# A change to a kernel

A Trainium2 kernel in Tile for eight cores. Each change is traced through the code before it is run; then its result is given, and at the end why.

## The inputs

From the reference program:

~~~python
D_MODEL = 1024
BATCH = 1
SEQ = 256
DEPTH = 2
D_MIX = D_MODEL
SB_WIDTH = D_MIX // 2
CONV_WIDTH = D_MIX - SB_WIDTH
SB_HEAD_DIM = 64
SB_HEADS = SB_WIDTH // SB_HEAD_DIM
CONV_K = 3
Q_BLOCK = 128
D_FF = 7 * D_MODEL // 2
N_EXPERTS = 8
TOP_K = 2
D_PLE = 256
N_DENSE = (DEPTH + 1) // 2
N_MOE = DEPTH // 2
D_IN_PROJ = 3 * SB_WIDTH + 3 * CONV_WIDTH
EPS = 1e-6
kernel_name = "hybrid_stickbreak_shortconv_moe_ple"
_drawn_inputs = setup_float32
def setup_float32(seed: int = 0) -> dict:
    key = jax.random.key(0)
    ks = jax.random.split(key, 24)
    def nrm(k, shape, scale):
        return jax.random.normal(k, shape, jnp.float32) * scale
    def gain(k, shape):
        return 1.0 + 0.02 * jax.random.normal(k, shape, jnp.float32)
    return {
        "x": nrm(ks[0], (BATCH, SEQ, D_MODEL), 1.0),
        "p": nrm(ks[1], (DEPTH, BATCH, SEQ, D_PLE), 1.0),
        "mix_norm_g": gain(ks[2], (DEPTH, D_MODEL)),
        "w_in": nrm(ks[3], (DEPTH, D_MODEL, D_IN_PROJ), D_MODEL ** -0.5),
        "q_norm_g": gain(ks[4], (DEPTH, SB_HEAD_DIM)),
        "k_norm_g": gain(ks[5], (DEPTH, SB_HEAD_DIM)),
        "conv_w": nrm(ks[6], (DEPTH, CONV_K, CONV_WIDTH), CONV_K ** -0.5),
        "conv_b": nrm(ks[7], (DEPTH, CONV_WIDTH), 0.02),
        "attn_out_g": gain(ks[8], (DEPTH, SB_WIDTH)),
        "conv_out_g": gain(ks[9], (DEPTH, CONV_WIDTH)),
        "w_o": nrm(ks[10], (DEPTH, D_MIX, D_MODEL), D_MIX ** -0.5),
        "ffn_norm_g": gain(ks[11], (DEPTH, D_MODEL)),
        "dense_w1": nrm(ks[12], (N_DENSE, D_MODEL, D_FF), D_MODEL ** -0.5),
        "dense_w3": nrm(ks[13], (N_DENSE, D_MODEL, D_FF), D_MODEL ** -0.5),
        "dense_w2": nrm(ks[14], (N_DENSE, D_FF, D_MODEL), D_FF ** -0.5),
        "router_w": nrm(ks[15], (N_MOE, D_MODEL, N_EXPERTS), D_MODEL ** -0.5),
        "moe_w1": nrm(ks[16], (N_MOE, N_EXPERTS, D_MODEL, D_FF), D_MODEL ** -0.5),
        "moe_w3": nrm(ks[17], (N_MOE, N_EXPERTS, D_MODEL, D_FF), D_MODEL ** -0.5),
        "moe_w2": nrm(ks[18], (N_MOE, N_EXPERTS, D_FF, D_MODEL), D_FF ** -0.5),
        "ple_norm_g": gain(ks[19], (DEPTH, D_MODEL)),
        "ple_gate_w": nrm(ks[20], (DEPTH, D_MODEL, D_MODEL), D_MODEL ** -0.5),
        "ple_proj_w": nrm(ks[21], (DEPTH, D_PLE, D_MODEL), D_PLE ** -0.5),
    }
def setup_float32(seed=0):
    import zlib
    import numpy as np
    out = dict(_drawn_inputs(seed))
    spreads = {}
    factors = {'q_norm_g': 3.925,
     'k_norm_g': 7.594,
     'attn_out_g': 2.98,
     'conv_out_g': 2.71,
     'ple_norm_g': 29.512,
     'ffn_norm_g': 3.111}
    for name, (base, spread) in spreads.items():
        noise = np.random.default_rng([zlib.crc32(name.encode()), seed]).standard_normal(out[name].shape)
        drawn = base * np.exp(spread * noise) if base else spread * noise
        out[name] = __import__('jax').numpy.asarray(drawn.astype(out[name].dtype))
    for name, factor in factors.items():
        out[name] = (out[name] * factor).astype(out[name].dtype)
    return out
def setup_inputs():
    return {k: jnp.asarray(v).astype(jnp.bfloat16) for k, v in setup_float32(0).items()}
~~~

## The kernel

This version passes the check below. Parts that the changes do not touch are left out, as marked.

~~~python
from concourse import mybir
import concourse.bass as bass
AX = ("core_a", "core_b", "hbm")
BF = mybir.dt.bfloat16
F16 = mybir.dt.float16
F32 = mybir.dt.float32
F32R = mybir.dt.float32r
U32 = mybir.dt.uint32
I32 = mybir.dt.int32
AF = mybir.ActivationFunctionType
ALU = mybir.AluOpType
EPS = 1e-6
# ... lines 13 to 30 left out
def kernel(tc, ins, outs):
    nc = tc.nc
    V, S, T, P = nc.vector, nc.scalar, nc.tensor, nc.gpsimd
    from contextlib import ExitStack
    with ExitStack() as es:
        cst = es.enter_context(tc.sbuf_pool(name="cst", bufs=1))
        tmp = es.enter_context(tc.sbuf_pool(name="tmp", bufs=1))
        ring = es.enter_context(tc.sbuf_pool(name="ring", bufs=NR))
        early_es = ExitStack()
        early = early_es.enter_context(tc.sbuf_pool(name="early", bufs=1))
        psp = es.enter_context(tc.psum_pool(name="psp", bufs=2))
        def pA(shape=(128, 512), dt=F32):
            return psp.tile(list(shape), dt, name="pA")
        def pB(shape=(128, 512), dt=F32):
            return psp.tile(list(shape), dt, name="pB")
        def pS(shape=(128, 512), dt=F32):
            return psp.tile(list(shape), dt, name="pS")
# ... lines 48 to 51 left out
        def table(name, after=()):
            t = S.preload_act_table_set(name)
            for a in after:
                tc.add_manual_dep(t.ins, a.ins.name, NOSYNC, reason="table")
            es.enter_context(tc.issue_after(t.ins))
        ET = mybir.EngineType
        es.enter_context(tc.manual_schedule(engines={ET.PE, ET.Activation, ET.DVE}))
        table("natural_log_exp_and_others")
        mxd = cst.tile([128, 2, 8, 128], F16, name="mxd")
        h1d = cst.tile([128, 2, 8, 128], F16, name="h1d")
# ... lines 62 to 75 stand in the diff
        def exchange(dst, src, **kw):
            s = cc.sems[semi[0]]
            semi[0] += 1
            inc = cc.remote_dma_broadcast_einops(dst, src, remote_sem=s, **kw)
            cc.wait_inc(s, inc, acquire=[dst])
        def allgather(dst, src):
            exchange(dst, src, repeat="R p f -> S p R f")
        def alltoall(dst, src):
            exchange(dst, src, rearrange="R p S f -> S p R f")
        pend = []
        mark_t = cst.tile([128, 1], F32, name="mark_t")
        def window(n):
            if not n:
                return
            trig = cc.last_trigger
            m = P.memset(mark_t[:], 0.0)
            tc.add_manual_dep(m.ins, trig.ins.name, NOSYNC, reason="window")
            for _ in range(n):
                if pend:
                    i = pend.pop(0)()
                    tc.add_manual_dep(i.ins, m.ins.name, SYNC, reason="window")
# ... lines 97 to 102 stand in the diff
        D2 = P.dma_start
        L(out=xt[:, 0, :], in_=xr[:, 0, :])
        L(out=xt[:, 1, :], in_=xr[:, 1, :])
        pid_sp = nc.sync.partition_id()
        nc.scalar.dma_start(out=G[0:16, :], in_=ins["mix_norm_g"].rearrange("l (j p) -> (l j) p", p=128))
        win = [early.tile([128, 8, 6, 64], BF, name=f"win{l}") for l in range(2)]
        def win_loads(l):
            v = ins["w_in"][l].rearrange("(j p) (s n) -> p j s n", p=128, s=6)
            return [
                (lambda slot=slot, seg=seg: L(out=win[l][:, :, slot, :], in_=v[:, :, seg, bass.ds(pid_sp * 64, 64)]))
                for slot, seg in ((0, 0), (1, 3), (2, 1), (3, 4), (4, 2), (5, 5))
            ]
        for f in win_loads(0):
            f()
        xo = early.tile([128, 2, 128], BF, name="xo")
        L(out=xo[:], in_=xr[:, :, bass.ds(pid_sp * 128, 128)])
        D2(out=G[64:66, 0:64], in_=ins["q_norm_g"][:, :])
        D2(out=G[66:68, 0:64], in_=ins["k_norm_g"][:, :])
        D2(out=G[64:70, 64:128], in_=ins["conv_w"].rearrange("l i c -> (l i) c"))
# ... lines 122 to 129 stand in the diff
            return [
                lambda: L(out=wo[l][0:64], in_=ins["w_o"][l, 0:512].rearrange("(r p) n -> p r n", p=64)),
                lambda: L(out=wo[l][64:128], in_=ins["w_o"][l, 512:1024].rearrange("(r p) n -> p r n", p=64)),
            ]
        def gw_loads(l):
            return [lambda: L(out=gw[l][:], in_=ins["ple_gate_w"][l].rearrange("(j p) n -> p j n", p=128))]
        for f in wo_loads(0):
            f()
        dw1 = ring.tile([128, 4096], BF, name="wk")
        dw3 = ring.tile([128, 4096], BF, name="wk")
        dw2 = ring.tile([128, 4096], BF, name="wk")
        w1v = dw1[:, 0:3584].rearrange("p (j f) -> p j f", j=8)
        w3v = dw3[:, 0:3584].rearrange("p (j f) -> p j f", j=8)
        w2v = dw2[0:112].rearrange("p (k n) -> p k n", k=4)
        for t, nm in ((w1v, "dense_w1"), (w3v, "dense_w3")):
            v = ins[nm][0].rearrange("(j p) f -> p j f", p=128)
# ... lines 146 to 165 stand in the diff
        def moe_load(nm, g, hh):
            def go():
                if hh == 0:
                    k = len(mw)
                    mw[nm, g] = (late2[0] if NR <= k < NR + NL else ring).tile([128, 4096], BF, name="wk")
                t = mw[nm, g]
                if nm == "moe_w2":
                    o = t[:].rearrange("p (k n) -> p k n", k=4)[:, hh * 2 : hh * 2 + 2]
                    i = ins[nm][0, 0, g * 512 : g * 512 + 512].rearrange("(k p) n -> p k n", p=128)[:, hh * 2 : hh * 2 + 2]
                else:
                    o = t[:].rearrange("p (j f) -> p j f", j=8)[:, hh * 4 : hh * 4 + 4]
                    i = ins[nm][0, 0].rearrange("(j p) f -> p j f", p=128)[:, hh * 4 : hh * 4 + 4, g * 512 : g * 512 + 512]
                return L(out=o, in_=i)
# ... lines 179 to 182 left out
        idb = cst.tile([128, 128], BF, name="idb")
        V.tensor_scalar(out=idb[:], in0=d[:], scalar1=0.0, scalar2=None, op0=ALU.is_equal)
        onb = cst.tile([128, 128], BF, name="onb")
        V.memset(onb[:], 1.0)
        epsc = cst.tile([128, 1], F32, name="epsc")
        V.memset(epsc[:], EPS)
        on32 = cst.tile([128, 64], F32, name="on32")
# ... lines 190 to 192 left out
        GT = cst.tile([128, 72], F32, name="GT")
        warm0 = pW((128, 128))
        for _ in range(14):
            T.matmul(warm0[:], onb[:], onb[:], start=True, stop=True)
        xT = early.tile([128, 2, 8, 128], F16, name="xT")
        sqx = tmp.tile([128, 2, 8, 128], BF, name="sq")
        for b in range(2):
            for h in range(2):
                hs = slice(h * 4, h * 4 + 4)
# ... lines 202 to 210 left out
        for _ in range(8):
            T.matmul(warm0[:], onb[:], onb[:], start=True, stop=True)
        idh = cst.tile([128, 128], F16, name="idh")
# ... lines 214 to 218 left out
        ngm = cst.tile([128, 2, 128], BF, name="ngm")
        P.memset(ngm[:, 0], 0.0)
        P.tensor_scalar(out=ngm[:, 1], in0=d[:], scalar1=0.0, scalar2=-1e30, op0=ALU.is_le, op1=ALU.mult)
        tris = cst.tile([128, 128], BF, name="tris")
        P.tensor_scalar(out=tris[:], in0=d[:], scalar1=0.0, scalar2=None, op0=ALU.is_gt)
        ng32 = cst.tile([128, 128], F32, name="ng32")
        P.memset(ng32[:], -1.0)
        obd = cst.tile([128, 128], BF, name="obd")
        P.memset(obd[:], 0.0)
        P.memset(obd[0:64, 0:64], 1.0)
        P.memset(obd[64:128, 64:128], 1.0)
        mhalf = cst.tile([128, 2], F32, name="mhalf")
        P.memset(mhalf[:], -0.5)
        io8 = cst.tile([128, 8], F32, name="io8")
# ... lines 233 to 245 stand in the diff
                V.tensor_scalar(out=t3[:, j].bitcast(F16), in0=t3[:, j], scalar1=GT[:, col + j : col + j + 1], scalar2=None, op0=ALU.mult)
        def scale_win(l, js):
            for j in js:
                w = win[l][:, j].rearrange("p s n -> p (s n)")
                V.tensor_scalar(out=w.bitcast(F16), in0=w, scalar1=GT[:, l * 8 + j : l * 8 + j + 1], scalar2=None, op0=ALU.mult)
        def squares(src, b):
            sq = sqt[0]
            V.tensor_tensor(out=sq[:, b, 0:3], in0=src[:, b, 0:3], in1=src[:, b, 0:3], op=ALU.mult)
            S.activation(sq[:, b, 5:8], src[:, b, 5:8], AF.Square)
            V.tensor_tensor(out=sq[:, b, 3:5], in0=src[:, b, 3:5], in1=src[:, b, 3:5], op=ALU.mult)
        sqt = [None]
        def new_sq():
            sqt[0] = tmp.tile([128, 2, 8, 128], BF, name="sq")
            return sqt[0]
        JS = (0, 1, 2, 5, 6, 7, 3, 4)
        def warm(n, ps=None):
            if ps is None:
                ps = pW((128, 128))
            for _ in range(n):
                T.matmul(ps[:, 0:128], onb[:], onb[:], start=True, stop=True)
        def colsum(ps, sq, b, ones):
            for i, j in enumerate(JS):
                T.matmul(ps, ones, sq[:, b, j], start=(i == 0), stop=(i == 7))
        def rsq(out, in_, scale, lnt=None):
            t = out if lnt is None else lnt
            S.activation(t, in_, AF.Ln, bias=epsc[0 : out.shape[0]], scale=scale)
            return S.activation(out, t, AF.Exp, scale=-0.5)
        hres = [None]
        hres[0] = early.tile([128, 2, 128], F32, name="hresx")
        def own_x():
            ps = pS((128, 2, 128), BF)
# ... lines 277 to 282 stand in the diff
        hi = slice(64, 128)
        lo = slice(0, 64)
        def mix(l, hT, sq, hooks):
            w = win[l]
            for b in range(2):
                if sq is None:
                    sq = new_sq()
                if l:
                    squares(hT, b)
            def hook(name):
                for f in hooks.get(name, ()):
                    f()
            def W(m, j):
                t = w[:, j, 2 * m : 2 * m + 2, :].rearrange("p a n -> p (a n)")
                return t.bitcast(F16) if l else t
            pq = [pA((128, 2, 128)) for b in range(2)]
# ... lines 299 to 425 stand in the diff
            o = [pA((128, 128)) for b in range(2)]
            scr = pW((128, 128))
            r = early.tile([128, 2, 128], F16, name="rm")
            lnt = early.tile([128, 2, 128], F32, name="lnm")
            ms = early.tile([128, 2, 8, 128], F16, name="big")
            for b in range(2):
                squares(mxd, b)
            for f in hooks:
                f()
            for b in range(2):
                colsum(s[b][:], sq, b, obd[:])
                rsq(r[:, b], s[b][:], 1.0 / 512, lnt[:, b])
# ... lines 438 to 462 stand in the diff
            def second(k, b):
                for m in range(8):
                    T.matmul(o[b * 2 + m // 4][:, m % 4], w2v[:, k, m * 128 : m * 128 + 128], a[0:112, k, b], start=(k == 0 and m % 4 == 0), stop=(k == 3), skip_group_check=True)
# ... lines 466 to 472 stand in the diff
                V.tensor_tensor(out=u1[0:112], in0=y[0:112, 0], in1=r[0:112], op=ALU.mult)
                sg = early.tile([128, 2, 128], F32, name="sg", bufs=2)
                last[:] = [S.activation(sg[0:112], u1[0:112], AF.Silu)]
                u3 = early.tile([128, 2, 128], F32, name="u3", bufs=2)
                V.tensor_tensor(out=u3[0:112], in0=y[0:112, 1], in1=r[0:112], op=ALU.mult)
                V.tensor_tensor(out=a[0:112, f], in0=u3[0:112], in1=sg[0:112], op=ALU.mult)
                for g in hooks.get(f, ()):
# ... lines 480 to 495 stand in the diff
            for b in range(2):
                second(0, b)
            y3 = pA((128, 2, 2, 128))
            for b in range(2):
                first(3, y3, b)
            act(2, y2)
# ... lines 502 to 506 left out
            table("natural_log_exp_and_others", last)
            for b in range(2):
                second(3, b)
                V.tensor_copy(pay[:, b, 0:4], o[b * 2][:])
                S.copy(pay[:, b, 4:8], o[b * 2 + 1][:])
                alltoall(ffd[:, b], pay[:, b])
        def ple_pT(l):
            ps = pS((128, 2, 2, 128), BF)
            for b in range(2):
                for k in range(2):
                    T.transpose(ps[:, k, b], pt[:, l, b, k * 128 : k * 128 + 128], idb[:])
            pT = early.tile([128, 2, 2, 128], BF, name="pT")
            V.tensor_copy(pT[:], ps[:])
            return pT
        pp0 = early.tile([128, 2, 128], F32, name="pp0")
        pp1 = cst.tile([128, 2, 128], F32, name="pp1")
        def ple_proj0():
            pT = ple_pT(0)
# ... lines 525 to 531 stand in the diff
            for b in range(2):
                for k in range(2):
                    T.matmul(ps[:, b], pT[:, k, b], pw[:, 1, k], start=(k == 0), stop=(k == 1))
            V.tensor_scalar(out=pp1[:], in0=ps[:], scalar1=0.5, scalar2=None, op0=ALU.mult)
        mix(
            0,
            xT,
# ... lines 539 to 562 stand in the diff
                3: [lambda: scale_rows(gw[0], 32)],
            }
        )
        ple_proj0()
        warm(8)
        ps = [pS((128, 128)) for b in range(2)]
        h2 = early.tile([128, 2, 128], F32, name="h2r")
        pay = tmp.tile([128, 2, 128], F16, name="hpay")
        for b in range(2):
            for j in range(8):
                T.matmul(ps[b][:], idh[:], ffd[:, b, j], start=(j == 0), stop=(j == 7))
            V.tensor_tensor(out=pay[:, b], in0=ps[b][:], in1=h1[:, b], op=ALU.add)
            allgather(h2d[:, b], pay[:, b])
        for b in range(2):
            V.tensor_tensor(out=h2[:, b], in0=ps[b][:], in1=h1[:, b], op=ALU.add)
# ... lines 578 to 620 stand in the diff
        for b in range(2):
            ps = pS((128, 128))
            lg = pB((128, 9))
            T.transpose(ps[:], hg[:, b], idf[:])
            T.matmul(lg[:, 0:8], hg[:, b], rw32[:], start=True, stop=True)
            T.matmul(lg[:, 8:9], hs[:, b], on32[:, 0:1], start=True, stop=True)
            S.copy(pay1[:, b, 0:64].bitcast(F16), ps[:])
            V.tensor_copy(pay1[:, b, 64:73], lg[:])
            allgather(tkd[:, b], pay1[:, b])
        early_es.close()
        late = es.enter_context(tc.sbuf_pool(name="late", bufs=1, reuse_waits="tile"))
        late2.append(es.enter_context(tc.sbuf_pool(name="late2", bufs=NL, reuse_waits="tile")))
        window(60)
        ps = pA((128, 2, 128))
        for b in range(2):
# ... lines 636 to 642 stand in the diff
        V.tensor_reduce(out=red[:], in_=tkd[:, :, :, 64:73].rearrange("p b r e -> p b e r"), axis=mybir.AxisListType.X, op=ALU.add)
        rt = small([128, 2], "rt")
        rsq(rt[:], red[:, :, 8], 1.0 / 1024)
        mxv = small([128, 2, 8], "mxv")
        for b in range(2):
            V.max(mxv[:, b], red[:, b, 0:8])
        mkb = small([128, 2, 8], "mkb", BF)
        V.tensor_tensor(out=mkb[:], in0=red[:, :, 0:8], in1=mxv[:, :, 1:2].broadcast_to([128, 2, 8]), op=ALU.is_ge)
        ps = pS((128, 2, 8))
        T.matmul(ps[:, 0], tris[:], mkb[:, 0], start=True, stop=True)
        T.matmul(ps[:, 1], tris[:], mkb[:, 1], start=True, stop=False)
        T.matmul(ps[:, 1], onb[:], mkb[:, 0], start=False, stop=True)
        warm(8)
        sr = small([128, 2, 8], "sr")
        V.tensor_tensor(out=sr[:], in0=mkb[:], in1=rt[:].unsqueeze(2).broadcast_to([128, 2, 8]), op=ALU.mult)
        own = small([128, 2, 2], "own")
        V.tensor_copy(own[:, 1, :].unsqueeze(2), sr[:, :, bass.ds(pid_v, 1)])
        V.tensor_copy(own[:, 0, :].unsqueeze(2), ps[:, :, bass.ds(pid_v, 1)])
# ... lines 661 to 663 left out
        pos = small([128, 2, 8], "pos")
        V.tensor_copy(pos[:], ps[:])
        g2 = small([128, 2, 2], "g2")
# ... lines 667 to 673 stand in the diff
            for j in range(4):
                for b in range(2):
                    T.matmul(ps[:, j], tkd[:, b, q * 4 + j, 0:64].bitcast(F16), sel[:, b], start=(b == 0), stop=(b == 1))
# ... lines 677 to 683 stand in the diff
        cm = late.tile([128, 8, 2, C], F16, name="cm")
        combT = late.tile([128, 8, 2, 128], F16, name="combT")
        def down(g, h):
# ... lines 687 to 689 left out
        for g in range(7):
            y = [pA((128, 4, C)), pB((128, 4, C))]
            for yi, nm in ((0, "moe_w1"), (1, "moe_w3")):
                w = mw[nm, g][:].rearrange("p (j f) -> p j f", j=8)
                for f in range(4):
                    for j in range(8):
                        T.matmul(y[yi][:, f], w[:, j, f * 128 : f * 128 + 128], X[:, j], start=(j == 0), stop=(j == 7))
# ... lines 697 to 758 left out
        def finish_layer(main):
# ... lines 760 to 762 left out
            pay = tmp.tile([128, 2, 128], F16, name="hpay")
# ... lines 764 to 776 left out
            sq = new_sq()
            g = pA((128, 2, 128))
            ssq = pS((128, 2))
            r = small([128, 2], "rt")
            sg = tmp.tile([128, 2, 128], F32, name="sgp")
# ... lines 782 to 856 left out
        with tc.If(fullest > C):
            y2 = late.tile([128, 8, 2, 128], F16, name="y2")
            z2 = V.memset(y2[:], 0.0)
            for st in stores:
                tc.add_manual_dep(z2.ins, st.ins.name, SYNC, reason="the output buffer is received into again")
# ... lines 862 to 868 left out
~~~

## The check

Each version is built for the chip and then run in the instruction-level simulator with its race detector on. The run must end, and the outputs must be finite and agree with the reference within bounds. A version can fail by a data race, a semaphore race, a deadlock, NaN or inf, wrong values, a read of memory that it has not written, or a refusal by the build. The simulator fills memory that was never written with NaN and refuses most reads of bytes that still belong to an earlier tile. Tile gives a tile its slot at its first write; tiles of one tag take their slots in the order in which the code first writes them, while other ready work may be reordered; a deadlock over slots is found when the kernel is built.

## Change 1, to the kernel above

~~~diff
--- before.py
+++ after.py
@@ -62,14 +62,15 @@
         ffd = cst.tile([128, 2, 8, 128], F16, name="ffd")
         h2d = cst.tile([128, 2, 8, 128], F16, name="h2d")
         h3d = h1d
+        ssd = cst.tile([128, 8, 2], F32, name="ssd")
         tkd = cst.tile([128, 2, 8, 80], F32, name="tkd")
         yyd = ffd[:, 0]
         oud = mxd[:].bitcast(BF)
         cc = es.enter_context(
             tc.collective(
                 replica_groups=[list(range(8))],
-                shared_outs=[t[:] for t in (mxd, h1d, ffd, h2d, tkd)],
-                sems=25,
+                shared_outs=[t[:] for t in (mxd, h1d, ssd, ffd, h2d, tkd)],
+                sems=26,
             )
         )
         semi = [0]
@@ -97,6 +98,7 @@
         pid_v = nc.vector.partition_id()
         G = cst.tile([72, 128], BF, name="G")
         V.memset(G[:], 0.0)
+        G2 = cst.tile([32, 128], BF, name="G2")
         xt = early.tile([128, 2, 1024], BF, name="xt")
         xr = ins["x"][0].rearrange("(b p) d -> p b d", p=128)
         L = nc.sync.dma_start
@@ -122,8 +124,8 @@
         D2(out=G[70:72, 64:128], in_=ins["conv_b"][:, :])
         D2(out=G[48:64, 0:64], in_=ins["attn_out_g"].rearrange("l (r p) -> (l r) p", p=64))
         D2(out=G[48:64, 64:128], in_=ins["conv_out_g"].rearrange("l (r p) -> (l r) p", p=64))
-        D2(out=G[16:32, :], in_=ins["ffn_norm_g"].rearrange("l (j p) -> (l j) p", p=128))
-        D2(out=G[32:48, :], in_=ins["ple_norm_g"].rearrange("l (j p) -> (l j) p", p=128))
+        D2(out=G2[0:16, :], in_=ins["ffn_norm_g"].rearrange("l (j p) -> (l j) p", p=128))
+        D2(out=G2[16:32, :], in_=ins["ple_norm_g"].rearrange("l (j p) -> (l j) p", p=128))
         wo = [early.tile([128, 8, 128], BF, name=f"wo{l}") for l in range(2)]
         gw = [(cst if l else early).tile([128, 8, 128], BF, name=f"gw{l}") for l in range(2)]
         def wo_loads(l):
@@ -146,20 +148,16 @@
             for hh in range(2):
                 L(out=t[:, hh * 4 : hh * 4 + 4], in_=v[:, hh * 4 : hh * 4 + 4])
         v = ins["dense_w2"][0].rearrange("(k p) n -> p k n", p=112)
-        L(out=w2v[:, 0:2], in_=v[:, 0:2])
-        for f in win_loads(1)[0:3]:
-            f()
-        pend.append(lambda: L(out=w2v[:, 2:4], in_=v[:, 2:4]))
+        pend += [lambda h=h: L(out=w2v[:, h * 2 : h * 2 + 2], in_=v[:, h * 2 : h * 2 + 2]) for h in range(2)]
         pw = early.tile([128, 2, 2, 128], BF, name="pw")
         pt = early.tile([128, 2, 2, 256], BF, name="pt")
         rw = cst.tile([128, 8], BF, name="rw")
-        pend += gw_loads(0)
         def p_loads(l):
             return [
                 lambda: L(out=pw[:, l], in_=ins["ple_proj_w"][l].rearrange("(k p) n -> p k n", p=128)),
                 lambda: L(out=pt[:, l], in_=ins["p"][l, 0].rearrange("(b p) d -> p b d", p=128)),
             ]
-        pend += p_loads(0) + p_loads(1) + win_loads(1)[3:6]
+        pend += p_loads(0) + p_loads(1) + gw_loads(0) + win_loads(1)
         pend += wo_loads(1) + [lambda: L(out=rw[:], in_=ins["router_w"][0])] + gw_loads(1)
         mw = {}
         late2 = []
@@ -233,13 +231,18 @@
         P.iota(io8[:], [[1, 8]], base=0, channel_multiplier=0, allow_small_or_imprecise_dtypes=True)
         ioc = cst.tile([128, C], F16, name="ioc")
         P.iota(ioc[:], [[1, C]], base=0, channel_multiplier=0, allow_small_or_imprecise_dtypes=True)
-        gown = cst.tile([128, 1], F32, name="gown")
+        gown = cst.tile([128, 2], F32, name="gown")
         def gains():
             gps = pB((128, 72), BF)
             T.transpose(gps[:], G[:], idb[0:72, 0:72])
-            V.tensor_copy(GT[:, 16:72], gps[:, 16:72])
+            V.tensor_copy(GT[:, 48:72], gps[:, 48:72])
             V.tensor_scalar(out=GT[0:64, 64:66], in0=GT[0:64, 64:66], scalar1=0.125, scalar2=None, op0=ALU.mult)
-            V.tensor_copy(gown[:], GT[:, bass.ds(pid_v + 24, 1)])
+        def gains2():
+            gps = pB((128, 32), BF)
+            T.transpose(gps[:], G2[:], idb[0:32, 0:32])
+            V.tensor_copy(GT[:, 16:48], gps[:])
+            V.tensor_copy(gown[:, 0:1], GT[:, bass.ds(pid_v + 16, 1)])
+            V.tensor_copy(gown[:, 1:2], GT[:, bass.ds(pid_v + 24, 1)])
             V.tensor_scalar(out=GT[:, 40:48], in0=GT[:, 40:48], scalar1=16.0, scalar2=None, op0=ALU.mult)
         def scale_rows(t3, col, js=range(8)):
             for j in js:
@@ -277,6 +280,9 @@
             for b in range(2):
                 T.transpose(ps[:, b], xo[:, b], idb[:])
             S.copy(hres[0][:], ps[:])
+        hxg = early.tile([128, 2, 128], F32, name="tt")
+        def scale_x():
+            V.tensor_scalar(out=hxg[:], in0=hres[0][:], scalar1=gown[:, 0:1], scalar2=None, op0=ALU.mult)
         cu = [early.tile([128, 2 + 256], F32, name=f"cu{l}") for l in range(2)]
         for l in range(2):
             P.memset(cu[l][:, 0:2], 0.0)
@@ -299,127 +305,183 @@
             ssq = [pS((128, 128)) for b in range(2)]
             scr = pW((128, 128))
             p3 = pW((128, 2, 128))
-            sqk, v1, lnr, r, r2, pk, rq, qn, kn, z, aa, nn, ww = ([None, None] for _ in range(13))
+            sqk, v1, lnr, pk, rq, qn, kn, z, aa, nn, ww = ([None, None] for _ in range(11))
+            r = early.tile([128, 2, 128], F32, name="r")
+            r2 = early.tile([128, 2, 128], F32, name="r2")
+            ur = early.tile([128, 2, 128], F32, name="ur")
+            tt = early.tile([128, 2, 128], F32, name="tt")
+            pay = early.tile([128, 2, 128], F16, name="mpay")
+            cw = 64 + 3 * l
+            for b in range(2):
+                sqk[b] = early.tile([64, 2, 128], F32R, name=f"sqk{b}")
+                v1[b] = early.tile([64, 128], F32, name=f"v1{b}")
+                rq[b] = early.tile([64, 2, 128], F32, name=f"rq{b}")
+                lnr[b] = early.tile([128, 128], F32, name=f"lnr{b}")
+                aa[b] = early.tile([128, 2, 128], F32, name=f"aa{b}")
             def proj(b, m):
                 for j in range(8):
                     T.matmul(pq[b][:, m], W(m, j), hT[:, b, j], start=(j == 0), stop=(j == 7))
-                if m:
-                    sqk[b] = early.tile([64, 2, 128], F32R, name=f"sqk{b}")
-                    S.activation(sqk[b][:], pq[b][lo], AF.Square)
-            def sums(b):
-                colsum(ssq[b][:], sq, b, onb[:])
-                v1[b] = early.tile([64, 128], F32, name=f"v1{b}")
-                V.tensor_scalar(out=v1[b][:], in0=ssq[b][lo], scalar1=EPS / 1024, scalar2=EPS * EPS, op0=ALU.mult, op1=ALU.add)
+            def proj3(b):
+                for j in range(8):
+                    T.matmul(p3[:, b], W(2, j), hT[:, b, j], start=(j == 0), stop=(j == 7))
             def qk_sums(b):
                 pk[b] = pB((64, 2, 128))
                 T.matmul(pk[b][:], on32r[:], sqk[b][:], start=True, stop=True)
-                rq[b] = early.tile([64, 2, 128], F32, name=f"rq{b}")
-                V.scalar_tensor_tensor(out=rq[b][:], in0=pk[b][:], scalar=1.0 / 64, in1=v1[b][:].unsqueeze(1).broadcast_to([64, 2, 128]), op0=ALU.mult, op1=ALU.add)
-                rsq(rq[b][:], rq[b][:], 1.0)
-            def proj3(b):
-                for j in range(8):
-                    T.matmul(p3[:, b], W(2, j), hT[:, b, j], start=(j == 0), stop=(j == 7))
-            def token_r(b):
-                lnr[b] = early.tile([128, 128], F32, name=f"lnr{b}")
-                S.activation(lnr[b][:], ssq[b][:], AF.Ln, bias=epsc[:], scale=1.0 / 1024)
-                S.activation(r[:, b], lnr[b][:], AF.Exp, scale=-0.5)
-                S.activation(r2[hi, b], lnr[b][hi], AF.Exp, scale=-1.0)
-            def qk(b):
-                kn[b] = early.tile([64, 128], F32, name=f"kn{b}")
-                V.scalar_tensor_tensor(out=kn[b][:], in0=pq[b][lo, 1], scalar=GT[lo, 66 + l : 67 + l], in1=rq[b][:, 1], op0=ALU.mult, op1=ALU.mult)
-                qn[b] = early.tile([64, 128], F32, name=f"qn{b}")
-                V.scalar_tensor_tensor(out=qn[b][:], in0=pq[b][lo, 0], scalar=GT[lo, 64 + l : 65 + l], in1=rq[b][:, 0], op0=ALU.mult, op1=ALU.mult)
+            def logits(b):
                 z[b] = pB((128, 2, 128))
                 T.matmul(z[b][:, 0 : b + 1], idb[:], ngm[:, 1 - b : 2], start=True, stop=False)
                 for kb in range(b + 1):
                     T.matmul(z[b][:, kb], kn[kb][:], qn[b][:], start=False, stop=(kb == b))
-            r = early.tile([128, 2, 128], F32, name="r")
-            r2 = early.tile([128, 2, 128], F32, name="r2")
-            if l == 0:
-                for b in range(2):
-                    proj(b, 0)
-                sums(0)
-                for b in range(2):
-                    proj(b, 1)
-                sums(1)
-                for b in range(2):
-                    qk_sums(b)
-                hook("gains")
-            else:
-                for b in range(2):
-                    for m in range(2):
-                        proj(b, m)
-                for b in range(2):
-                    sums(b)
-                    qk_sums(b)
-            for b in range(2):
-                lnr[b] = early.tile([128, 128], F32, name=f"lnr{b}")
-                aa[b] = early.tile([128, 2, 128], F32, name=f"aa{b}")
-            S.activation(lnr[0][:], ssq[0][:], AF.Ln, bias=epsc[:], scale=1.0 / 1024)
-            proj3(0)
-            qk(0)
-            hook("dve_a")
-            proj3(1)
-            qk(1)
-            S.activation(r[:, 0], lnr[0][:], AF.Exp, scale=-0.5)
-            S.activation(aa[0][:, 0], z[0][:, 0], AF.Abs)
-            S.activation(r2[hi, 0], lnr[0][hi], AF.Exp, scale=-1.0)
-            S.activation(aa[0][:, 0], aa[0][:, 0], AF.Exp, scale=-1.0)
-            S.activation(lnr[1][:], ssq[1][:], AF.Ln, bias=epsc[:], scale=1.0 / 1024)
-            S.activation(aa[0][:, 0], aa[0][:, 0], AF.Ln, bias=1.0)
-            S.activation(aa[1][:], z[1][:], AF.Abs)
-            S.activation(r[:, 1], lnr[1][:], AF.Exp, scale=-0.5)
-            S.activation(aa[1][:], aa[1][:], AF.Exp, scale=-1.0)
-            S.activation(r2[hi, 1], lnr[1][hi], AF.Exp, scale=-1.0)
-            S.activation(aa[1][:], aa[1][:], AF.Ln, bias=1.0)
-            def soft(b):
-                nk = b + 1
-                nn[b] = early.tile([128, 2, 128], F32, name=f"nn{b}")
-                V.scalar_tensor_tensor(out=nn[b][:, 0:nk], in0=z[b][:, 0:nk], scalar=0.0, in1=aa[b][:, 0:nk], op0=ALU.max, op1=ALU.add)
+            def later(b):
                 if b:
                     T.matmul(z[b][:, 0:2], trin[:], nn[b][:], start=False, stop=False, skip_group_check=True)
                     T.matmul(z[b][:, 0], ng32[:], nn[b][:, 1], start=False, stop=True, skip_group_check=True)
                 else:
                     T.matmul(z[b][:, 0], trin[:], nn[b][:, 0], start=False, stop=True, skip_group_check=True)
+            def a_sqk(b):
+                S.activation(sqk[b][:], pq[b][lo], AF.Square)
+            def a_lnr(b):
+                S.activation(lnr[b][:], ssq[b][:], AF.Ln, bias=epsc[:], scale=1.0 / 1024)
+            def a_r(b):
+                S.activation(r[:, b], lnr[b][:], AF.Exp, scale=-0.5)
+            def a_r2(b):
+                S.activation(r2[hi, b], lnr[b][hi], AF.Exp, scale=-1.0)
+            def a_rq1(b):
+                S.activation(rq[b][:], rq[b][:], AF.Ln, bias=epsc[0:64], scale=1.0)
+            def a_rq2(b):
+                S.activation(rq[b][:], rq[b][:], AF.Exp, scale=-0.5)
+            def a_soft(b, i):
+                t = aa[b][:, 0 : b + 1]
+                if i == 0:
+                    S.activation(t, z[b][:, 0 : b + 1], AF.Abs)
+                elif i == 1:
+                    S.activation(t, t, AF.Exp, scale=-1.0)
+                else:
+                    S.activation(t, t, AF.Ln, bias=1.0)
+            def a_w(b):
                 ww[b] = early.tile([128, 2, 128], F16, name=f"ww{b}")
-                S.activation(ww[b][:, 0:nk], z[b][:, 0:nk], AF.Exp)
+                S.activation(ww[b][:, 0 : b + 1], z[b][:, 0 : b + 1], AF.Exp)
+            def d_v1(b):
+                V.tensor_scalar(out=v1[b][:], in0=ssq[b][lo], scalar1=EPS / 1024, scalar2=EPS * EPS, op0=ALU.mult, op1=ALU.add)
+            def d_rq(b):
+                V.scalar_tensor_tensor(out=rq[b][:], in0=pk[b][:], scalar=1.0 / 64, in1=v1[b][:].unsqueeze(1).broadcast_to([64, 2, 128]), op0=ALU.mult, op1=ALU.add)
+            def d_qk(b):
+                kn[b] = early.tile([64, 128], F32, name=f"kn{b}")
+                V.scalar_tensor_tensor(out=kn[b][:], in0=pq[b][lo, 1], scalar=GT[lo, 66 + l : 67 + l], in1=rq[b][:, 1], op0=ALU.mult, op1=ALU.mult)
+                qn[b] = early.tile([64, 128], F32, name=f"qn{b}")
+                V.scalar_tensor_tensor(out=qn[b][:], in0=pq[b][lo, 0], scalar=GT[lo, 64 + l : 65 + l], in1=rq[b][:, 0], op0=ALU.mult, op1=ALU.mult)
+            def d_nn(b):
+                nk = b + 1
+                nn[b] = early.tile([128, 2, 128], F32, name=f"nn{b}")
+                V.scalar_tensor_tensor(out=nn[b][:, 0:nk], in0=z[b][:, 0:nk], scalar=0.0, in1=aa[b][:, 0:nk], op0=ALU.max, op1=ALU.add)
+            def d_ur(b):
+                V.tensor_tensor(out=ur[hi, b], in0=pq[b][hi, 0], in1=r2[hi, b], op=ALU.mult)
+            def d_cu(b):
+                V.tensor_tensor(out=cu[l][hi, 2 + b * 128 : 130 + b * 128], in0=pq[b][hi, 1], in1=ur[hi, b], op=ALU.mult)
+            def d_conv(b, i):
+                c = cu[l][hi, b * 128 + 2 - i : b * 128 + 130 - i]
+                if i == 0:
+                    V.tensor_scalar(out=tt[hi, b], in0=c, scalar1=GT[hi, cw + 2 : cw + 3], scalar2=GT[hi, 70 + l : 71 + l], op0=ALU.mult, op1=ALU.add)
+                else:
+                    V.scalar_tensor_tensor(out=tt[hi, b], in0=c, scalar=GT[hi, cw + 2 - i : cw + 3 - i], in1=tt[hi, b], op0=ALU.mult, op1=ALU.add)
+            def d_pay(b):
+                V.tensor_tensor(out=pay[hi, b], in0=tt[hi, b], in1=vb[hi, b], op=ALU.mult)
+            if l == 0:
+                for b in range(2):
+                    proj(b, 0)
+                colsum(ssq[0][:], sq, 0, onb[:])
+                for b in range(2):
+                    proj(b, 1)
+                a_lnr(0)
+                a_r2(0)
+                a_sqk(0)
+                a_sqk(1)
+                d_v1(0)
+                d_ur(0)
+                d_cu(0)
+                qk_sums(0)
+                colsum(ssq[1][:], sq, 1, onb[:])
+                qk_sums(1)
+                a_r(0)
+            else:
+                proj(0, 0)
+                proj(0, 1)
+                a_sqk(0)
+                colsum(ssq[0][:], sq, 0, onb[:])
+                d_v1(0)
+                a_lnr(0)
+                qk_sums(0)
+                proj(1, 0)
+                proj(1, 1)
+                a_r2(0)
+                a_r(0)
+                d_ur(0)
+                d_cu(0)
+                a_sqk(1)
+                colsum(ssq[1][:], sq, 1, onb[:])
+                qk_sums(1)
+            for b in range(2):
+                proj3(b)
+            d_rq(0)
+            d_v1(1)
+            a_rq1(0)
+            a_lnr(1)
+            a_rq2(0)
+            d_rq(1)
+            hook("gains")
+            a_rq1(1)
+            a_r2(1)
+            a_rq2(1)
+            a_r(1)
+            warm(8, scr)
+            d_qk(0)
+            d_ur(1)
+            logits(0)
+            a_soft(0, 0)
+            a_soft(0, 1)
+            a_soft(0, 2)
+            d_qk(1)
             warm(6, scr)
-            soft(0)
-            vT = early.tile([64, 2, 128], F16, name="vT")
-            V.tensor_tensor(out=vT[:], in0=p3[lo], in1=r[lo], op=ALU.mult)
+            logits(1)
+            a_soft(1, 0)
+            a_soft(1, 1)
+            a_soft(1, 2)
+            d_cu(1)
+            d_conv(0, 0)
+            vb = early.tile([128, 2, 128], F16, name="vb")
+            V.tensor_tensor(out=vb[:], in0=p3[:], in1=r[:], op=ALU.mult)
+            d_nn(0)
+            warm(5, scr)
+            later(0)
+            a_w(0)
             pv = pS((128, 2, 64), F16)
             for b in range(2):
-                T.transpose(pv[:, b], vT[:, b], idh[lo, lo])
-            warm(5, scr)
-            ur = early.tile([128, 2, 128], F32, name="ur")
-            for b in range(2):
-                V.tensor_tensor(out=ur[hi, b], in0=pq[b][hi, 0], in1=r2[hi, b], op=ALU.mult)
-            for b in range(2):
-                V.tensor_tensor(out=cu[l][hi, 2 + b * 128 : 130 + b * 128], in0=pq[b][hi, 1], in1=ur[hi, b], op=ALU.mult)
+                T.transpose(pv[:, b], vb[lo, b], idh[lo, lo])
+            d_conv(0, 1)
             vt = early.tile([128, 2, 64], F16, name="vt")
             V.tensor_copy(vt[:], pv[:])
-            tt = early.tile([128, 256], F32, name="tt")
-            cw = 64 + 3 * l
-            pay = early.tile([128, 2, 128], F16, name="mpay")
+            d_conv(0, 2)
+            d_pay(0)
+            d_conv(1, 0)
+            d_nn(1)
+            d_conv(1, 1)
+            d_conv(1, 2)
+            d_pay(1)
             av = pS((128, 2, 128))
             def attend(b):
                 for kb in range(b + 1):
                     T.matmul(av[0:64, b], vt[:, kb], ww[b][:, kb], start=(kb == 0), stop=(kb == b))
                 S.copy(pay[lo, b], av[0:64, b])
-            V.tensor_scalar(out=tt[hi], in0=cu[l][hi, 2:258], scalar1=GT[hi, cw + 2 : cw + 3], scalar2=GT[hi, 70 + l : 71 + l], op0=ALU.mult, op1=ALU.add)
-            soft(1)
-            V.scalar_tensor_tensor(out=tt[hi], in0=cu[l][hi, 1:257], scalar=GT[hi, cw + 1 : cw + 2], in1=tt[hi], op0=ALU.mult, op1=ALU.add)
-            V.scalar_tensor_tensor(out=tt[hi], in0=cu[l][hi, 0:256], scalar=GT[hi, cw : cw + 1], in1=tt[hi], op0=ALU.mult, op1=ALU.add)
-            t3 = tt[hi].rearrange("p (b n) -> p b n", b=2)
-            V.tensor_tensor(out=t3, in0=t3, in1=r[hi], op=ALU.mult)
-            V.tensor_tensor(out=pay[hi], in0=t3, in1=p3[hi], op=ALU.mult)
+                allgather(mxd[:, b], pay[:, b])
+            warm(8, scr)
             attend(0)
-            allgather(mxd[:, 0], pay[:, 0])
+            warm(3, scr)
+            later(1)
+            a_w(1)
             warm(6, scr)
             attend(1)
-            allgather(mxd[:, 1], pay[:, 1])
             hook("end")
-            warm(24, scr)
+            warm(18, scr)
         def wo_stage(l, hooks, done):
             sq = new_sq()
             s = [pS((128, 128)) for b in range(2)]
@@ -438,25 +500,24 @@
             warm(10, scr)
             def scaled(b, h):
                 V.tensor_tensor(out=ms[:, b, h * 4 : h * 4 + 4], in0=mxd[:, b, h * 4 : h * 4 + 4], in1=r[:, b].unsqueeze(1).broadcast_to([128, 4, 128]), op=ALU.mult)
-            scaled(0, 0)
-            scaled(0, 1)
-            scaled(1, 0)
+            for b in range(2):
+                for h in range(2):
+                    scaled(b, h)
             for b in range(2):
                 for j in range(8):
                     T.matmul(o[b][:], wo[l][:, j, :].bitcast(F16), ms[:, b, j], start=(j == 0), stop=(j == 7))
                 done(b, o[b])
-                if b == 0:
-                    scaled(1, 1)
             return o
         def ffn0(hooks):
             hT = h1d
-            sq = new_sq()
-            for b in range(2):
-                squares(hT, b)
-            for f in hooks.get("start", ()):
-                f()
-            ssq = pS((128, 2, 128))
-            r = early.tile([128, 2, 128], F32, name="rf")
+            r = early.tile([128, 2, 128], F32, name="r")
+            red = tmp.tile([128, 2], F32, name="rt")
+            V.tensor_reduce(out=red[:], in_=ssd[:].rearrange("p r b -> p b r"), axis=mybir.AxisListType.X, op=ALU.add)
+            ex = rsq(red[:], red[:], 1.0 / 1024)
+            table("silu_and_others", [ex])
+            dg = early.tile([128, 2, 128], F16, name="vb")
+            for b in range(2):
+                V.tensor_scalar(out=dg[:, b], in0=idh[:], scalar1=red[:, b : b + 1], scalar2=None, op0=ALU.mult)
             a = early.tile([128, 4, 2, 128], F16, name="a0")
             o = [pW((128, 4, 128)), pW((128, 4, 128)), pB((128, 4, 128)), pB((128, 4, 128))]
             pay = early.tile([128, 2, 8, 128], F16, name="big")
@@ -466,7 +527,7 @@
             def first(f, y, b):
                 for yi, w in ((0, w1v), (1, w3v)):
                     for j in range(8):
-                        T.matmul(y[0:112, yi, b], w[:, j, f * 112 : f * 112 + 112].bitcast(F16), hT[:, b, j], start=(j == 0), stop=(j == 7))
+                        T.matmul(y[0:112, yi, b], w[:, j, f * 112 : f * 112 + 112], hT[:, b, j], start=(j == 0), stop=(j == 7))
             last = []
             def act(f, y):
                 u1 = early.tile([128, 2, 128], F32, name="u1", bufs=2)
@@ -480,16 +541,15 @@
                     g()
             y0 = pA((128, 2, 2, 128))
             first(0, y0, 0)
-            colsum(ssq[:, 0], sq, 0, onb[:])
             first(0, y0, 1)
-            colsum(ssq[:, 1], sq, 1, onb[:])
-            ex = rsq(r[:], ssq[:], 1.0 / 1024)
-            table("silu_and_others", [ex])
             y1 = pA((128, 2, 2, 128))
-            for b in range(2):
-                first(1, y1, b)
+            first(1, y1, 0)
+            pr = pS((128, 2, 128))
+            T.matmul(pr[:], onb[:], dg[:], start=True, stop=True)
+            V.tensor_copy(r[:], pr[:])
+            first(1, y1, 1)
             act(0, y0)
-            y2 = pA((128, 2, 2, 128))
+            y2 = pS((128, 2, 2, 128))
             for b in range(2):
                 first(2, y2, b)
             act(1, y1)
@@ -525,7 +585,7 @@
             ps = pS((128, 2, 128))
             for k in range(2):
                 T.matmul(ps[:], pw[:, 0, k], pT[:, k], start=(k == 0), stop=(k == 1))
-            V.tensor_scalar(out=pp0[:], in0=ps[:], scalar1=0.5, scalar2=None, op0=ALU.mult)
+            V.tensor_copy(pp0[:], ps[:])
         def ple_proj1():
             pT = ple_pT(1)
             ps = pS((128, 2, 128))
@@ -539,24 +599,28 @@
             sqx,
             {
                 "gains": [gains],
-                "dve_a": [lambda: scale_rows(wo[0], 48, range(4))],
-                "pe_a": [],
-                "end": [own_x, lambda: scale_rows(wo[0], 48, range(4, 8)), lambda: scale_rows(w1v, 16)],
+                "end": [own_x, lambda: scale_rows(wo[0], 48), gains2, scale_x],
             },
         )
-        window(6)
+        window(4)
         pay0 = tmp.tile([128, 2, 128], F16, name="hpay")
         hx = hres[0]
         def send_h1(b, o):
-            V.tensor_tensor(out=pay0[:, b], in0=o[:], in1=hx[:, b], op=ALU.add)
+            V.scalar_tensor_tensor(out=pay0[:, b], in0=o[:], scalar=gown[:, 0:1], in1=hxg[:, b], op0=ALU.mult, op1=ALU.add)
             allgather(h1d[:, b], pay0[:, b])
-        o = wo_stage(0, [lambda: scale_rows(w3v, 16, range(5))], send_h1)
+        o = wo_stage(0, [], send_h1)
         h1 = cst.tile([128, 2, 128], F32, name="h1r")
+        hs = early.tile([128, 2, 128], F32, name="ur")
+        spay = tmp.tile([128, 2], F32, name="spay")
+        ps = pS((128, 2))
         for b in range(2):
             V.tensor_tensor(out=h1[:, b], in0=o[b][:], in1=hx[:, b], op=ALU.add)
-        scale_rows(w3v, 16, range(5, 8))
-        window(15)
-        warm(24)
+            S.activation(hs[:, b], h1[:, b], AF.Square)
+            T.matmul(ps[:, b : b + 1], hs[:, b], on32[:, 0:1], start=True, stop=True)
+        V.tensor_copy(spay[:], ps[:])
+        allgather(ssd[:], spay[:])
+        window(13)
+        warm(12)
         ffn0(
             {
                 2: [lambda: scale_win(1, range(8))],
@@ -578,43 +642,53 @@
         window(3)
         warm(16)
         sq = new_sq()
-        g = pA((128, 2, 128))
-        ssq = pS((128, 2, 128))
+        g = [pA((128, 128)) for b in range(2)]
+        ssq = [pS((128, 128)) for b in range(2)]
+        r = early.tile([128, 2, 128], F32, name="r")
+        sg = tmp.tile([128, 2, 128], F32, name="sgp")
+        lnt = early.tile([128, 2, 128], F32, name="lnm")
+        h3 = early.tile([128, 2, 128], F32, name="h3r")
+        pay = tmp.tile([128, 2, 128], F16, name="hpay")
         for b in range(2):
             squares(h2d, b)
         for b in range(2):
             for j in range(8):
-                T.matmul(g[:, b], gw[0][:, j].bitcast(F16), h2d[:, b, j], start=(j == 0), stop=(j == 7))
-            colsum(ssq[:, b], sq, b, onb[:])
-        r = early.tile([128, 2, 128], F32, name="rf")
-        ex = rsq(r[:], ssq[:], 1.0 / 1024)
-        table("silu_and_others", [ex])
-        sg = tmp.tile([128, 2, 128], F32, name="sgp")
-        V.tensor_tensor(out=sg[:], in0=g[:], in1=r[:], op=ALU.mult)
-        th = S.activation(sg[:], sg[:], AF.Tanh, scale=0.5)
-        table("natural_log_exp_and_others", [th])
-        V.scalar_tensor_tensor(out=sg[:], in0=sg[:], scalar=1.0, in1=pp0[:], op0=ALU.add, op1=ALU.mult)
-        h3 = early.tile([128, 2, 128], F32, name="h3r")
-        pay = tmp.tile([128, 2, 128], F16, name="hpay")
-        for b in range(2):
-            V.tensor_tensor(out=pay[:, b], in0=sg[:, b], in1=h2[:, b], op=ALU.add)
-            allgather(h3d[:, b], pay[:, b])
+                T.matmul(g[b][:], gw[0][:, j].bitcast(F16), h2d[:, b, j], start=(j == 0), stop=(j == 7))
+            colsum(ssq[b][:], sq, b, onb[:])
+        def gate(b, i):
+            t = sg[:, b]
+            if i == 0:
+                S.activation(lnt[:, b], ssq[b][:], AF.Ln, bias=epsc[:], scale=1.0 / 1024)
+            elif i == 1:
+                S.activation(r[:, b], lnt[:, b], AF.Exp, scale=-0.5)
+                V.scalar_tensor_tensor(out=t, in0=g[b][:], scalar=-1.0, in1=r[:, b], op0=ALU.mult, op1=ALU.mult)
+            elif i == 2:
+                S.activation(t, t, AF.Exp)
+            elif i == 3:
+                S.activation(t, t, AF.Ln, bias=1.0)
+            elif i == 4:
+                S.activation(t, t, AF.Exp, scale=-1.0)
+            else:
+                V.tensor_tensor(out=t, in0=t, in1=pp0[:, b], op=ALU.mult)
+                V.tensor_tensor(out=pay[:, b], in0=t, in1=h2[:, b], op=ALU.add)
+                allgather(h3d[:, b], pay[:, b])
+        for b, i in ((0, 0), (0, 1), (0, 2), (1, 0), (0, 3), (1, 1), (0, 4), (0, 5), (1, 2), (1, 3), (1, 4), (1, 5)):
+            gate(b, i)
         V.tensor_tensor(out=h3[:], in0=sg[:], in1=h2[:], op=ALU.add)
         window(7)
         warm(20)
         ple_proj1()
         h3g = early.tile([128, 2, 128], F32, name="h3g")
-        V.tensor_scalar(out=h3g[:], in0=h3[:], scalar1=gown[:], scalar2=None, op0=ALU.mult)
-        warm(44)
+        V.tensor_scalar(out=h3g[:], in0=h3[:], scalar1=gown[:, 1:2], scalar2=None, op0=ALU.mult)
+        warm(6)
         rw32 = cst.tile([128, 8], F32, name="rw32")
         mix(1, h3d, None, {"end": [lambda: scale_rows(wo[1], 56), lambda: V.tensor_copy(rw32[:], rw[:])]})
         window(3)
-        hg = early.tile([128, 2, 128], F32, name="hg")
-        hs = early.tile([128, 2, 128], F32, name="hs")
+        hg = early.tile([128, 2, 128], F32, name="r2")
         pay1 = tmp.tile([128, 2, 80], F32, name="tpay")
         P.memset(pay1[:, :, 73:80], 0.0)
         def send_tokens(b, o):
-            V.scalar_tensor_tensor(out=hg[:, b], in0=o[:], scalar=gown[:], in1=h3g[:, b], op0=ALU.mult, op1=ALU.add)
+            V.scalar_tensor_tensor(out=hg[:, b], in0=o[:], scalar=gown[:, 1:2], in1=h3g[:, b], op0=ALU.mult, op1=ALU.add)
             V.tensor_tensor(out=h1[:, b], in0=o[:], in1=h3[:, b], op=ALU.add)
             S.activation(hs[:, b], h1[:, b], AF.Square)
         wo_stage(1, [], send_tokens)
@@ -636,7 +710,7 @@
             T.transpose(ps[:, b], h1[:, b], idf[:])
         h1t = cst.tile([128, 2, 128], F32, name="h1t")
         V.tensor_copy(h1t[:], ps[:])
-        warm(40)
+        warm(30)
         def small(shape, name, dt=F32):
             return tmp.tile(list(shape), dt, name=name)
         red = small([128, 2, 9], "red")
@@ -667,7 +741,6 @@
         V.tensor_tensor(out=g2[:, :, 1], in0=mxv[:, :, 1], in1=mxv[:, :, 0], op=ALU.subtract)
         V.tensor_tensor(out=g2[:, :, 1], in0=g2[:, :, 1], in1=rt[:], op=ALU.mult)
         ex = S.activation(g2[:, :, 1], g2[:, :, 1], AF.Exp)
-        table("silu_and_others", [ex])
         X = late.tile([128, 8, C], F16, name="X")
         for q in range(2):
             ps = pB((128, 4, C))
@@ -677,7 +750,7 @@
             if q == 0:
                 V.tensor_copy(X[:, 0:4], ps[:])
             else:
-                S.copy(X[:, 4:8], ps[:])
+                table("silu_and_others", [S.copy(X[:, 4:8], ps[:])])
         A = late.tile([128, 28, C], F16, name="A")
         warm(10)
         yo = [pW((128, 4, C)), pW((128, 4, C))]
~~~

### Trace

1. Hunks in order.
 - Collective: new `ssd` `cst` tile [128,8,2] F32, added to `shared_outs`; `sems` 25 to 26.
 - New `G2` [32,128]; the ffn and ple gain loads move from `G[16:48]` into it.
 - `dense_w2` halves and the `win_loads(1)` pieces move into `pend`, reordered.
 - `gown` becomes [128,2]; `gains` is split, `gains2` reads `G2`.
 - `hxg` takes `early` tag "tt"; `scale_x` fills it.
 - `mix` is rewritten in small helpers; tags r, r2, ur, tt, mpay, vb.
 - `wo_stage` reorders `scaled`; `ffn0` takes its norm from `ssd`, with tags "r", "vb", "rt", and `y2` from `pS`; `w1v` loses its bitcast.
 - `pp0` becomes a plain copy.
 - Layer 0: `send_h1` uses `gown[:, 0:1]` and `hxg`; `hs` takes `early` tag "ur"; `spay` is gathered into `ssd`; windows become 4 and 13.
 - The gate becomes Exp/Ln steps; `hg` moves to tag "r2", and the line allocating `hs` under tag "hs" goes.
 - Warm counts change; the last table load follows `S.copy`.

2. Collective. One exchange is added, `allgather(ssd[:], spay[:])`, and `sems` rises by one. Both batch columns of `spay` are written by `V.tensor_copy(spay[:], ps[:])` after two matmuls fill `ps[:, 0:1]` and `ps[:, 1:2]`. Source "R p f -> S p R f" gives [128,8,2], the shape of `ssd`. The count agrees.

3. `G2`. Two lists of 2 x 8 rows cover partitions 0-15 and 16-31, so all 32 rows of 128 are written although there is no memset. `T.transpose(gps[:], G2[:], idb[0:32, 0:32])` gives [128,32], copied into `GT[:, 16:48]`. `gown[:, 0:1]` reads column `pid_v + 16`, the layer 0 ffn gain; `gown[:, 1:2]` reads `pid_v + 24`, layer 1. Column 32 on is ple, as `scale_rows(gw[0], 32)` expects. `gains` still copies 48:72. Is `gown` read before `gains2`? The hook list is `[own_x, ..., gains2, scale_x]`, and `send_h1` follows. Closed by that order and the tracked dependencies.

4. Loads. The first window takes 4 from `pend`, and the list starts with 2 `dense_w2` halves, then 4 `p_loads`. The next takes 13: 1 `gw_loads(0)`, 6 `win_loads(1)`, 2 `wo_loads(1)`, `rw`, 1 `gw_loads(1)` make 11, then 2 beyond. 4+13 = 17 = 2+4+1+6+2+1+1. The list comes out exactly, before `ffn0` reads them.

5. PSUM in `mix`, two slots per tag. `pB`: `pk[0]`, `pk[1]`, then for layer 0 `gps`, then `z[0]`, `z[1]`. `gps` needs `pk[0]`, freed by `d_rq(0)`; `z[0]` needs `pk[1]`, freed by `d_rq(1)`; `z[1]` needs `gps`, freed by the copy in `gains`. All of these stand earlier in the code. `pS`: `ssq[0]`, `ssq[1]`, `pv`, `av`; the ssq readers `a_lnr`, `d_v1` come first. No cycle.

6. `mix` values. `r2` = exp(-ln) = r squared; `ur` = pq x r squared, `cu` = pq x ur. `d_conv(0, i)` reads columns `2-i` to `130-i`, all within the memset pair and block 0; `d_conv(1, 0)` follows `d_cu(1)`. `vb` holds p3 x r in both halves: the low half goes to the transposes, the high half into `d_pay`. `pay[lo, b]` comes from `attend` and `pay[hi, b]` from `d_pay`, both before `allgather`. The formulas match the removed ones.

7. `ffn0`. The sum over cores of squared `h1` gives one value per token and batch; `dg` is a diagonal of it, and ones times `dg` spreads it over partitions. `h1d` now carries the ffn gain through `gown[:, 0:1]` and `hxg`, so unscaled `w1v`, `w3v` are consistent. The bf16 weight with F16 moving data has the same pair of dtypes as `W` with `xT` in layer 0. `y2` from `pS` follows `pr`, which is copied out before.

8. Gate. `sg` = -g r, then Exp, Ln(1+.), Exp(-.) is sigmoid(g r). Formerly 0.5 times (tanh(half)+1), which is the same, and `pp0` drops its 0.5. `pp1` keeps 0.5; its consumer `finish_layer` is left out and unchanged.

9. Shared tags in `early`, one slot each. `hxg` on "tt": first written in the "end" hook after the `tt` of layer 0, last read in `send_h1` of layer 0, before the `tt` of layer 1. Closed. `r` in `ffn0`, then in the gate, then in `mix(1)`: each is finished before the next one's first write. `hg` on "r2" is allocated after `mix(1)`, and the last readers of that `r2` are `d_ur`. Closed.

10. `hs` on "ur". The line `hs = early.tile([128, 2, 128], F32, name="ur")` stands before `ffn0`. It is first written by `S.activation(hs[:, b], h1[:, b], AF.Square)` after `wo_stage(0, ...)`, taking the slot once the `ur` of layer 0 is done. Then `mix(1, ...)` calls `ur = early.tile([128, 2, 128], F32, name="ur")`, first written by `d_ur(0)`. Is `hs` finished by then? The hunk removes `hs = early.tile([128, 2, 128], F32, name="hs")` and adds nothing in its place. The lines from the first `hs` to `send_tokens` are all printed or in the diff, and the helpers called between bind no outer `hs`.

11. So `send_tokens` in layer 1 writes the same old tile: `S.activation(hs[:, b], h1[:, b], AF.Square)`, and `T.matmul(lg[:, 8:9], hs[:, b], on32[:, 0:1], ...)` reads it later still. A tile's release depends on all of its accessors, these included. The slot count of "ur" is 1 (`bufs=1`, no override). `d_ur(0)` of layer 1 therefore waits for the release of `hs`. That release waits for `send_tokens`, which takes `o` from `wo_stage(1, ...)`, which reads `mxd` gathered from `pay`, which `d_pay` makes from `cu`, which `d_cu` makes from `ur`. The chain returns to `d_ur(0)`.

12. Could order break the ring? The layer 1 square needs `o` through `h1`, a data dependency, so it cannot move ahead of `mix(1)`. The new `ur` has only the one slot. Nothing opens the cycle.

13. Weighing: the gains, windows, PSUM slots and arithmetic close. The retained `hs` over the one-slot tag "ur" closes a cycle that holds on every schedule and is met while the kernel is built, ahead of any numeric check. The forecast is a slot deadlock.

Verdict before the run: it deadlocks (chance of passing: 4 in 100).

### Result

The version deadlocked.

~~~text
concourse.bass_interp.DeadlockException: Deadlock detected!
Tile ur_1105 (needed by I-1165, InstTensorTensor from kernel.py::378) is waiting for a slot of tag 'ur' (without tag= or offset=, a tile's tag is its name) of pool 'early' (bufs=1); all of that tag's slots are held by ur_589.
Tile pB_1217 (needed by I-1218, InstMatmult from kernel.py::332) is waiting for a slot of tag 'pB' (without tag= or offset=, a tile's tag is its name) of pool 'psp' (bufs=2); all of that tag's slots are held by pB_1145, pB_1176.
If the tiles on a line above must be live at the same time, raise bufs= for their tag or give some of them another tag.
Core 0, ins I-1166, InstTensorTensor from kernel.py::380 deadlocked waiting for instruction I-1165, InstTensorTensor from kernel.py::378 to complete in instruction I-1166
Core 0, ins I-1194, InstTensorScalarPtr from kernel.py::367 deadlocked waiting for instruction I-1166, InstTensorTensor from kernel.py::380 to start in instruction I-1194
Core 0, ins I-1195, InstTensorScalarPtr from kernel.py::365 deadlocked waiting for instruction I-1194, InstTensorScalarPtr from kernel.py::367 to start in instruction I-1195
Core 0, ins I-1196, InstActivation from kernel.py::350 deadlocked waiting for instruction I-1194, InstTensorScalarPtr from kernel.py::367 to complete in instruction I-1196
Core 0, ins I-1197, InstActivation from kernel.py::344 deadlocked waiting for instruction I-1195, InstTensorScalarPtr from kernel.py::365 to complete in instruction I-1197
Core 0, ins I-1197, InstActivation from kernel.py::344 deadlocked waiting for instruction I-1196, InstActivation from kernel.py::350 to start in instruction I-1197
Core 0, ins I-1198, InstActivation from kernel.py::352 deadlocked waiting for instruction I-1196, InstActivation from kernel.py::350 to complete in instruction I-1198
Core 0, ins I-1198, InstActivation from kernel.py::352 deadlocked waiting for instruction I-1197, InstActivation from kernel.py::344 to start in instruction I-1198
[cut]
~~~

## Trying a fix

Steps 10 and 11 found it: `ur_1105`, needed by `d_ur(0)` of layer 1 (I-1165), waits for `ur_589`, the layer 0 `hs` that `send_tokens` reuses. `pB_1217` for `z[0]` only follows, since `d_rq(0)` queues behind it. A fresh `hs` after `mix(1)` ends the reuse.

~~~diff
--- before.py
+++ after.py
@@ -686,4 +686,5 @@
         window(3)
         hg = early.tile([128, 2, 128], F32, name="r2")
+        hs = early.tile([128, 2, 128], F32, name="ur")
         pay1 = tmp.tile([128, 2, 80], F32, name="tpay")
         P.memset(pay1[:, :, 73:80], 0.0)
~~~

The layer 0 `hs` now ends with its two column-sum matmuls, so layer 1 `ur` gets the slot; its last reader `d_cu(1)` precedes the new `hs`. No tag or space is added. The remaining risk is what the deadlock hid: in the gate, `Exp` of `-g r` can overflow to inf with gains near 29.5, though Ln and Exp should turn that into 0. Left-out lines weigh a little too. Chance of passing: 77 in 100.

The patched version produced NaN or inf.

~~~text
concourse.bass_interp.WorkerFailure: Worker process crashed during simulation: 1 (exit code 1), 2 (exit code 1), 3 (exit code 1), 4 (exit code 1), 5 (exit code 1), 6 (exit code 1), 7 (exit code 1), 8 (exit code 1)
Worker 1 raised bass_rust.NonfiniteError: dt.float32@sgp_972_set:[[256, 128], [1, 128]]_acted has 23 nonfinite elements, 0.140380859375%
(The other workers' errors are in this exception's `raised`, and on stderr.)
~~~

### A second try, on top of the first

The slot repair held: the build passed and a fault that the deadlock hid now shows. `sgp_972`, shape 128 x 128, is one `sg[:, b]` after an activation, with 23 of 16384 values (0.14%) nonfinite. The change replaced the bounded Tanh by Exp of `-g r`, which overflows float32 above 88.7. With `ple_norm_g` scaled by 29.512 and weights scaled by `D_MODEL ** -0.5`, the gate input has a spread near 29.5; 88.7 is about three spreads, passed on one side by about 0.13%. That Exp, `gate(b, 2)`, gives inf. The repair must bound its argument from above: a minimum with 40 right after the product keeps Exp near 2.4e17 and leaves a sigmoid of about 4e-18. Clamping here keeps the new Exp and Ln steps and serves both blocks; the printed softplus already takes Exp of `-abs(z)`.

~~~diff
--- before.py
+++ after.py
@@ -663,4 +663,5 @@
                 S.activation(r[:, b], lnt[:, b], AF.Exp, scale=-0.5)
                 V.scalar_tensor_tensor(out=t, in0=g[b][:], scalar=-1.0, in1=r[:, b], op0=ALU.mult, op1=ALU.mult)
+                V.tensor_scalar(out=t, in0=t, scalar1=40.0, scalar2=None, op0=ALU.min)
             elif i == 2:
                 S.activation(t, t, AF.Exp)
~~~

All three activations then stay finite: Exp reaches at most about 2.4e17, Ln about 40, and the last Exp 4e-18, which is indistinguishable from the true gate within any likely bound. The added Vector instruction works in place on the same tile with tracked dependencies, so no slot or space changes. What remains is layer 1 and the left-out final gate, which the run had not reached. Chance of passing: 84 in 100.

The patched version passed the check.

The run confirms both patches: with the new `hs` the build ended, and with the bound at 40 no value was nonfinite and the outputs agreed. The patched version was not run on a chip. For the check the patch cures both faults. It adds one Vector instruction per block and gives up gate values below about 4e-18, keeping the rest of the change. The figure 4e-18 is the floor of the last Exp and not its largest value: its result lies between about 4e-18 and 1. The left-out final gate needed no mending for this check.

## Why change 1 failed

The rule, from Tile's release per tile, is that a slot is freed only after all accessors of its tile, a late write through an old name included. A tag with `bufs=1` cannot hold the next tile until then. In the starting kernel the separate tag "hs", used only in layer 1, protected these lines.

The second fault has its own rule. Exp, Ln(1+.), Exp(-.) equals the sigmoid in exact arithmetic, but its first step has no upper bound, and the simulator refuses a nonfinite intermediate whatever the later steps would make of it. Where the inputs can carry the argument of such an Exp above about 88.7, the Exp overflows, so bound the argument from above, as here at 40, or keep a bounded function such as `AF.Tanh`. No run shows whether a chip would have given a wrong gate from the infinity; the bound removes the infinity itself. Before the change the bounded `AF.Tanh`, with scale 0.5, protected the gate. The `ALU.min` changes only values and frees no slot of "ur"; the fresh `hs` alone ends the deadlock.

On a chip. The build stops while the instructions are being ordered, so no program exists and nothing reaches a chip.

The trace in hindsight. The forecast was right. Steps 10 to 12 decided it, and the message confirms the tag, the pool and the waiting instruction.

Step 4, "then 2 beyond": nothing beyond is taken. The first window takes two `dense_w2` halves and `p_loads(0)`; the 13 are `p_loads(1)` (2), then 1 + 6 + 2 + 1 + 1 = 11.

Step 13, "the gains, windows, PSUM slots and arithmetic close": the arithmetic did not close. Step 8 tested only the algebra of the gate, not the range of its first Exp. The deadlock hid this while the kernel was built; the run of the first try met it, and the patched version bounds the argument.

Steps 2 and 7, "Both batch columns" and "per token and batch": `BATCH` is 1, and `b` counts the two blocks of 128 tokens.

The trace named no second fault, though there was one. The verdict rested on no left-out line.

To carry over. When a change gives a variable a second, earlier allocation under another buffer's one-slot tag and deletes the later allocation, find every later use through that name. A late use keeps the slot held across the tag's next first write, and the build deadlocks where that use depends on this write or is ordered behind it. When a change rewrites a bounded function through Exp, check the range of each step as well as the algebra.
